# A change to a kernel

A Trainium2 kernel in raw Bass. Each change is traced through the code before it is run; then its result is given, and at the end why.

## The inputs

From the reference program:

~~~python
D_MODEL = 1024
BATCH = 1
SEQ = 256
DEPTH = 2
GRID_W = 64
CTX_LEN = 256
HEAD_DIM = 64
ROPE_THETA = 10000.0
NORM_EPS = 1e-6
Q_BLOCK = 128
NEG_INF = -1e30
ADA_CHUNKS = 6
NA_HEADS = 8
NA_WIN_H = 8
NA_WIN_W = 16
DIFF_HEADS = 4
DIFF_V_DIM = 2 * HEAD_DIM
GQA_Q_HEADS = 8
GQA_KV_HEADS = 2
GQA_GROUP = GQA_Q_HEADS // GQA_KV_HEADS
MLA_HEADS = 8
MLA_NOPE = 64
MLA_ROPE = 32
MLA_QK = MLA_NOPE + MLA_ROPE
MLA_V = 64
MLA_Q_RANK = 256
MLA_KV_RANK = 128
D_FF = 2816
N_EXPERTS = 8
TOP_K = 2
D_FF_EXPERT = 3584
MOE_BLOCK = 128
N_EVEN = (DEPTH + 1) // 2
N_ODD = DEPTH // 2
EVEN_COLS = (NA_HEADS * HEAD_DIM, NA_HEADS * HEAD_DIM, NA_HEADS * HEAD_DIM,
             DIFF_HEADS * 2 * HEAD_DIM, DIFF_HEADS * 2 * HEAD_DIM, DIFF_HEADS * DIFF_V_DIM)
ODD_COLS = (GQA_Q_HEADS * HEAD_DIM, GQA_KV_HEADS * HEAD_DIM, GQA_KV_HEADS * HEAD_DIM,
            MLA_Q_RANK, MLA_KV_RANK, MLA_ROPE)
EVEN_IN = sum(EVEN_COLS)
ODD_IN = sum(ODD_COLS)
~~~

The reference program's inputs, by name, type and shape:

~~~text
x: float32 [1, 256, 1024]
c: float32 [1, 1024]
ctx: float32 [1, 256, 1024]
c_ctx: float32 [1024]
ada_w: float32 [2, 1024, 6144]
ada_b: float32 [2, 6144]
norm1_g: float32 [2, 1024]
norm2_g: float32 [2, 1024]
ev_w_in: float32 [1, 1024, 3072]
ev_w_out: float32 [1, 1024, 1024]
na_q_g: float32 [1, 64]
na_k_g: float32 [1, 64]
na_rpb: float32 [1, 8, 15, 31]
diff_q_g: float32 [1, 64]
diff_k_g: float32 [1, 64]
diff_lq1: float32 [1, 64]
diff_lk1: float32 [1, 64]
diff_lq2: float32 [1, 64]
diff_lk2: float32 [1, 64]
diff_subln_g: float32 [1, 128]
ffn_w_gate: float32 [1, 1024, 2816]
ffn_w_up: float32 [1, 1024, 2816]
ffn_w_down: float32 [1, 2816, 1024]
od_w_in: float32 [1, 1024, 1184]
od_w_out: float32 [1, 1024, 1024]
gqa_q_g: float32 [1, 64]
gqa_k_g: float32 [1, 64]
mla_cq_g: float32 [1, 256]
mla_w_uq: float32 [1, 256, 768]
mla_ckv_g: float32 [1, 128]
mla_w_ukv: float32 [1, 128, 1024]
mla_q_g: float32 [1, 96]
mla_k_g: float32 [1, 96]
moe_router: float32 [1, 1024, 8]
moe_w1: float32 [1, 8, 1024, 3584]
moe_w3: float32 [1, 8, 1024, 3584]
moe_w2: float32 [1, 8, 3584, 1024]
~~~

## The kernel

This version passes the check below. Parts that the changes do not touch are left out, as marked.

~~~python
import math
from contextlib import ExitStack
import numpy as np
import concourse.bass as bass
from concourse import mybir
F32 = mybir.dt.float32
F32R = mybir.dt.float32r
I32 = mybir.dt.int32
ALU = mybir.AluOpType
ACT = mybir.ActivationFunctionType
AX = mybir.AxisListType
P = 128
D = 1024
KT = D // P
S_LAT = 256
S_ALL = 512
GRID_W = 64
# ... lines 18 to 27 left out
NE = 8
# ... lines 29 to 31 left out
CAP = 128
ROUNDS = -(-S_LAT // CAP)
LAM_INIT = 0.8 - 0.6 * math.exp(-0.3 * 0)
RING = 4
SLOT = 4096
# ... lines 37 to 63 left out
def rope_table(dim, tile):
    pos = np.arange(tile * P, tile * P + P)
# ... lines 66 to 74 left out
def shape_constants():
# ... lines 76 to 85 left out
    col = np.arange(GRID_W)
# ... lines 87 to 91 left out
class Chain:
    def __init__(self, eng, sem, reg=None, per=0):
        self.eng, self.sem, self.reg, self.per, self.n = eng, sem, reg, per, 0
    def after(self, ins):
        ins.then_inc(self.sem, 1)
        self.n += 1
        self.eng.wait_ge(self.sem, self.n if self.reg is None else self.reg * self.per + self.n)
def build_kernel(nc, a, out):
    with ExitStack() as ctx:
        def sb(name, shape, dt=F32):
            return ctx.enter_context(nc.sbuf_tensor(name, shape, dt))
        def sem(name):
            return ctx.enter_context(nc.semaphore(name))
        xT = sb("xT", [P, KT, S_ALL])
# ... lines 106 to 112 left out
        ada = sb("ada", [P, 2, 48, 2])
# ... lines 114 to 125 left out
        ring012 = sb("ring", [P, RING - 1, SLOT])
# ... lines 127 to 130 left out
        etab = sb("etab", [P, 3 * FU])
        with ExitStack() as early:
            ring3 = early.enter_context(nc.sbuf_tensor("ring3", [P, SLOT], F32))
            work = early.enter_context(nc.sbuf_tensor("work", [P, 16384], F32))
            hT = early.enter_context(nc.sbuf_tensor("hT", [P, KT, S_ALL], F32))
            scr = early.enter_context(nc.sbuf_tensor("scr", [P, 11, 512], F32))
        with ExitStack() as dense:
            dense.enter_context(nc.sbuf_tensor("ring3_kept", [P, SLOT], F32))
# ... lines 139 to 142 left out
            dense.enter_context(nc.sbuf_tensor("scr_kept", [P, 6, 512], F32))
            fsb = dense.enter_context(nc.sbuf_tensor("fsb", [P, FU], F32R))
        assert 16384 == (KT + 2 * HALF_T[0]) * S_ALL
        whi = sb("whi", [P, URING, UNIT], F32R)
        wlo = sb("wlo", [P, URING, UNIT], F32R)
# ... lines 148 to 158 stand in the diff
            return cst[:, o + lo:o + (w if hi is None else hi)]
        def vv(name):
            o, w = VEC_AT[name]
            return vec[:, o:o + w]
        ident = cv("ident")
        def rope_of(dim, tile):
            o = tile * 2 * dim
            n = "rope64" if dim == 64 else "rope32"
            return cv(n, o, o + dim), cv(n, o + dim, o + 2 * dim)
        def area(o, *dims):
            n = int(np.prod(dims))
            v = work[:, o:o + n]
# ... lines 171 to 179 left out
        QcT = area(0, 4, S_LAT)
        KcT = area(1024, 2, S_ALL)
        QdT = area(2048, 8, S_LAT)
# ... lines 183 to 185 left out
        cqT = area(10752, 2, S_LAT)
# ... lines 187 to 189 left out
        htok = btf[:, 0:2 * D].rearrange("p (a b) -> p a b", b=D)
        NI = ROUNDS * NE + 1
        def tail(o, *dims):
            n = int(np.prod(dims))
            v = btf[:, 2 * D + o:2 * D + o + n]
            if len(dims) == 2:
# ... lines 196 to 205 stand in the diff
        tn = [scr[:, 6 + i, :] for i in range(3)]
        acc = scr[:, 2:6, :]
# ... lines 208 to 218 left out
        for j in range(FT // 2):
            order += [("F0", j), ("A1", j)]
# ... lines 221 to 258 left out
        for nm in ("n00", "n01", "n10", "n11"):
# ... lines 260 to 262 left out
        for nm in ("L0", "L1", "UQ"):
            proj[nm] = {k: sem(f"proj{nm}_{k}") for k in
                        ("done", "squared", "reduced", "root", "taken", "normed", "rotated", "turned", "stored")}
        att = {}
        for nm in ("A0", "A1"):
            att[nm] = {k: sem(f"att{nm}_{k}") for k in
                       ("score", "max", "exp", "inverse", "scaled", "mixed", "turned", "copied", "pv", "out",
                        "osq", "ored", "oroot")}
        outp = {}
        for nm in ("O0", "O1"):
# ... lines 273 to 282 left out
        tok_rd = sem("expert_tokens_ready")
        rt_mm = sem("router_logits_done")
        rt_sel = sem("router_choice_ready")
        rt_ein = sem("router_exp_in")
# ... lines 287 to 300 stand in the diff
        m_silu = sem("expert_silu_ready")
        m_mul = sem("expert_hidden_ready")
        m_t = sem("expert_hidden_turned")
        m_hh = sem("expert_hidden_high_ready")
# ... lines 305 to 312 stand in the diff
                return 4 * j + (16 if j >= 6 else 0)
            return 24 + 4 * j + (20 if j >= 4 else 0)
        unit_src = []
        gate_at, up_at, down_at = {}, {}, {}
        for nm, js in (("F0", range(0, 6)), ("D0", range(0, 4)), ("F0", range(6, 11)), ("D0", range(4, 8))):
            for j in js:
                assert first_unit(nm, j) == len(unit_src)
                for q in range(2):
                    for z in range(2):
                        cs = slice(q * P, (q + 1) * P)
                        if nm == "F0":
# ... lines 324 to 349 left out
        for nm in ("O0", "O1"):
# ... lines 351 to 385 left out
        for c, t in [(0, 0), (0, 1)] + [(1, t) for t in range(4)] + [(2, t) for t in range(4)]:
# ... lines 387 to 400 left out
            elif c == 1:
# ... lines 402 to 409 left out
                if t < 2:
                    cq = tb[:, 256:512].unsqueeze(1)
                    un["groups"].append(dict(src=ps[b][:, 256:512].unsqueeze(1), sq=(256, 512), nh=1, hd=256,
                                             dst=cq, gain=vv("mla_cq_g"), outs=[cq], rope=None))
# ... lines 414 to 474 left out
        def att_plan(layer):
# ... lines 476 to 511 left out
            pairs = groups = banks = mixes = scales = 0
            for jb in jobs:
                jb["pair"], jb["group"], jb["banks0"] = pairs, groups, banks
                if jb["kind"] == "head":
# ... lines 516 to 518 left out
                banks += 2 if jb["kind"] == "head" else 1
                if jb["kind"] != "sub":
                    pairs += 1
                groups += jb["last"]
                jb["banks"], jb["mixes"], jb["scales"] = banks, mixes, scales
            by_pair = [jb for jb in jobs if jb["kind"] != "sub"]
            squares = sum(1 for jb in by_pair if jb["last"] and jb["kind"] == "diff")
            return dict(jobs=jobs, pairs=by_pair, squares=squares, outs=groups - squares, banks=banks)
        plans = {"A0": att_plan(0), "A1": att_plan(1)}
        LAG_TURN, LAG_PV = 2, 3
        NSTEP = {nm: len(pl["jobs"]) + LAG_PV + 1 for nm, pl in plans.items()}
        ROOT_STEP = 20
        def job_at(pl, i):
# ... lines 532 to 537 stand in the diff
            def load(g, dst, src, wait=True):
                if g >= RING and wait:
                    sp.wait_ge(*released[g - RING])
                sp.dma_start(dst, src).then_inc(slot_full[slot_of(g)], 16)
            def cols(w, c0, n):
                return w[:, c0:c0 + n].rearrange("(k p) n -> p k n", p=P)
            sp.dma_start(cond[:, :], a["cond"]).then_inc(s_cond, 16)
            sp.dma_start(xT[:, :, 0:S_LAT], a["xT"].rearrange("(k p) n -> p k n", p=P)).then_inc(s_x, 16)
            sp.dma_start(xT[:, :, S_LAT:S_ALL], a["ctxT"].rearrange("(k p) n -> p k n", p=P)).then_inc(s_x, 16)
# ... lines 547 to 553 stand in the diff
                    w, c0 = square[nm]
                    load(g, slot3(g, 512), cols(w, c0 + 512 * j, 512))
                elif nm == "F0":
                    load(g, slot3(g, 256)[:, 0:KT, :], cols(a["ffn_w_gate"], 256 * j, 256))
                    load(g, slot3(g, 256)[:, KT:2 * KT, :], cols(a["ffn_w_up"], 256 * j, 256), wait=False)
                elif nm == "D0":
                    r0 = (j // 4) * HALF_T[0] * P
                    rows = slice(r0, r0 + HALF_T[j // 4] * P)
# ... lines 562 to 568 left out
            def expert_chunk(e, c):
# ... lines 570 to 572 left out
                return m.rearrange("p (a b) -> p a b", b=D), w2[e, c - 14]
            def expert_load(e, c, sem_, value):
# ... lines 575 to 594 stand in the diff
            pool.memset(ones[:, :], 1.0).then_inc(s_ones, 1)
            rp = a["rpb"]
            pool.wait_ge(slot_full[3], 16)
            for rr in range(2):
                for h in range(8):
                    off = (h * RPB_DR + 1 - rr) * RPB_ROW + GRID_W - 1
                    pool.dma_start(bt[rr * 64:rr * 64 + 64, h, :, :],
                                   bass.AP(rp.tensor, off, [[2 * GRID_W - 2, 64], [RPB_ROW, 6], [1, 64]])).then_inc(s_bt, 16)
            pool.wait_ge(gain_rd, 1)
            def rotate(nm):
                s = proj[nm]
                for un in units[nm]:
# ... lines 607 to 612 left out
                    for gr in un["groups"]:
# ... lines 614 to 619 left out
                                ch.after(pool.tensor_tensor(o, gr["dst"], gb, ALU.mult))
# ... lines 621 to 623 left out
                            ch.after(pool.tensor_tensor(gr["dst"], gr["dst"], gb, ALU.mult))
# ... lines 625 to 632 left out
                        for c in range(2):
                            for ax in range(2):
                                ins = pool.tensor_tensor(b4[:, :, ax, c, :], x4[:, :, ax, 1 - c, :],
                                                         s4[:, ax, c, :].unsqueeze(1).to_broadcast([P, nh, q]), ALU.mult)
                        ch.after(ins)
                        for o in gr["outs"]:
                            ch.after(pool.tensor_tensor(o[:, :, r0:r0 + rl], va, vb, ALU.add))
                    pool.sem_inc(s["rotated"], 1)
            def att_pool(nm):
                s, pl = att[nm], plans[nm]
                for jb in pl["jobs"]:
                    if jb["kind"] != "head":
# ... lines 645 to 647 left out
                    for e in range(2):
                        c = (2 * i + e) % 64
                        pr = prob[2 * (i % 3) + e][:, 0:jb["nk"]]
# ... lines 651 to 663 stand in the diff
            act.dma_start(adab[:, :, :].rearrange("p a b -> p (a b)"), a["adab"]).then_inc(s_cst, 16)
            act.dma_start(ng[:, :, :, :].rearrange("p a b c -> p (a b c)"), a["ng"]).then_inc(s_cst, 16)
# ... lines 666 to 670 left out
            def root(nm, nt, summed=1):
                s = norm[nm]
                act.wait_ge(s["summed"], summed)
                act.activation(rt[:, 0:nt], ps[6][:, 0:nt], ACT.Sqrt, bias=eps[:, 0:1], scale=1.0 / D)\
                   .then_inc(s["root"], 1)
            def shift(nm, l, w, nt):
                s = norm[nm]
                n = 0
                for c in range(nt // S_LAT):
                    for k in range(KT):
                        n += 1
                        act.wait_ge(s["scaled"], n)
                        hv = hT[:, k, c * S_LAT:(c + 1) * S_LAT]
                        act.activation(hv, hv, ACT.Identity, bias=ada[:, l, 24 * w + k, c:c + 1])\
                           .then_inc(s["ready"], 1)
            def proj_act(nm):
# ... lines 687 to 706 left out
                def store(un):
                    v = un["v"]
                    act.wait_ge(s["turned"], v + 1)
                    bank = ps[4 + v % 2]
                    dst, rows = un["store"]
# ... lines 712 to 724 left out
            def att_act(nm):
                s, pl = att[nm], plans[nm]
                tiles = 0
                for i in range(NSTEP[nm]):
# ... lines 729 to 733 left out
                    if is_pair(jb):
                        n = jb["pair"]
                        for e in range(2):
                            c = (2 * n + e) % 64
                            act.wait_ge(s["max"], 2 * n + e + 1)
                            if n >= 3 and e == 0:
                                act.wait_ge(s["turned"], pl["pairs"][n - 3]["banks"])
# ... lines 741 to 744 left out
                    if jb is not None and jb["last"]:
# ... lines 746 to 753 left out
                        else:
                            act.activation(hT[:, 4 * jb["half"]:4 * jb["half"] + 4, t * P:(t + 1) * P],
                                           bank[:, :].rearrange("p (a b) -> p a b", b=P), ACT.Copy).then_inc(s["out"], 1)
                    jb = job_at(pl, i - LAG_TURN)
                    if jb is not None:
                        for e in range(2 if jb["kind"] == "head" else 1):
                            act.wait_ge(s["turned"], jb["banks0"] + e + 1)
# ... lines 761 to 771 left out
            for k in range(KT):
                if k >= 4:
                    act.wait_ge(norm["n00"]["summed"], k - 3)
                act.activation(sq[k % 4], xT[:, k, :], ACT.Square).then_inc(norm["n00"]["square"], 1)
            act.wait_ge(eps_set, 1)
            root("n00", S_ALL, KT)
            for j in range(4):
# ... lines 779 to 781 left out
                act.activation(adar[0:2, j % 2, :], ps[j % 2][0:2, :], ACT.Copy).then_inc(ada_row, 1)
# ... lines 783 to 788 left out
            def unit_high(u):
# ... lines 790 to 794 left out
                act.activation(unit_parts(u)[0], w, ACT.Copy).then_inc(f_hi, 1)
# ... lines 796 to 804 left out
            for u in range(UF, NUF + UF + 1):
                if u - UF - 1 in up_at:
                    f = up_at[u - UF - 1]
                    act.wait_ge(mul_rd, 2 + f + 1)
                    act.activation(hidh[:, kept(f), :], hbuf[f % 2], ACT.Copy).then_inc(f_hh, 1)
# ... lines 810 to 822 left out
            root("n11", S_LAT)
            shift("n11", 1, 1, S_LAT)
            for t in range(2):
                for hh in range(2):
                    act.wait_ge(tok_t, 2 * t + hh + 1)
                    act.activation(htok[:, t, hh * 512:(hh + 1) * 512], ps[2 * t + hh][:, :], ACT.Copy).then_inc(tok_rd, 1)
            act.wait_ge(rt_ein, 1)
# ... lines 830 to 836 stand in the diff
                    act.activation(xgr[:, 0, 4 * hh:4 * hh + 4, :], v3(ps[4 + hh][:, :], CAP), ACT.Copy)\
# ... lines 838 to 843 stand in the diff
                for h in range(NU):
                    if h == 3:
# ... lines 846 to 851 left out
                    if h % 4 == 2 and 0 <= j < 7:
                        act.wait_ge(m_t, n * 7 + (j + 1))
                        act.activation(hidr[:, 0, QF * j:QF * j + QF, :], v3(ps[2 + j % 2][:, :], CAP), ACT.Copy)\
# ... lines 855 to 859 left out
                        act.wait_ge(mslot_full[c % MRING], n * 112 + 16 * (c // MRING + 1))
                    act.wait_ge(m_pe, n * NU + (h + 1))
# ... lines 862 to 867 stand in the diff
            dve.memset(eps[:, :], EPS).then_inc(eps_set, 1)
            dve.wait_ge(s_cst, 80)
            for n in ("na_q_g", "diff_q_g", "gqa_q_g"):
                dve.tensor_scalar(vv(n), vv(n), HD ** -0.5, None, ALU.mult)
            dve.tensor_scalar(vv("mla_q_g"), vv("mla_q_g"), float(MLA_QK) ** -0.5, None, ALU.mult)
            dve.tensor_scalar(vv("diff_subln_g"), vv("diff_subln_g"), 1.0 - LAM_INIT, None, ALU.mult).then_inc(gain_rd, 1)
            dots = tn[2]
            ch.after(dve.tensor_tensor(dots[:, 0:64], vv("diff_lq1"), vv("diff_lk1"), ALU.mult))
            ch.after(dve.tensor_tensor(dots[:, 64:128], vv("diff_lq2"), vv("diff_lk2"), ALU.mult))
            dve.tensor_reduce(lamt[:, 0:2], v3(dots[:, 0:128], 64), AX.X, ALU.add).then_inc(lam_in, 1)
            def lam_dve():
                dve.wait_ge(lam_ex, 1)
                ch.after(dve.tensor_tensor(lamt[:, 4:5], lamt[:, 3:4], lamt[:, 2:3], ALU.subtract))
                ch.after(dve.tensor_scalar(lamt[:, 5:6], lamt[:, 4:5], -LAM_INIT, None, ALU.add))
            def bias_dve():
                dve.wait_ge(s_bt, 16 * 16)
                btv = bt[:, :, :, :].rearrange("p h u c -> p (h u) c")
                ch.after(dve.tensor_tensor(btv, btv, cv("mask").unsqueeze(1).to_broadcast([P, 48, GRID_W]), ALU.add))
            adam = ada[:, :, :, :].rearrange("p l m c -> p (l m) c")
            adabm = adab[:, :, :].rearrange("p l m -> p (l m)")
            def acc_step(g, par, nq, k, q, base):
# ... lines 889 to 892 left out
                col = scond[:, 2 * k + q:2 * k + q + 1]
# ... lines 894 to 902 left out
            def acc_take(n, m, nq):
                dve.wait_ge(sum_rd, n + 1)
                ms = slice(m, m + 4)
                dve.tensor_tensor(adam[:, ms, 0:nq], ps[6 + n % 2][:, 0:8].rearrange("p (m c) -> p m c", c=2)[:, :, 0:nq],
                                  adabm[:, ms].unsqueeze(2).to_broadcast([P, 4, nq]), ALU.add).then_inc(take_rd, 1)
# ... lines 908 to 914 left out
            def norm_dve(nm, l, w, nt):
# ... lines 916 to 918 left out
                for c in range(nt // S_LAT):
                    for k in range(KT):
                        tc = slice(c * S_LAT, (c + 1) * S_LAT)
                        dve.scalar_tensor_tensor(out=hT[:, k, tc], in0=xT[:, k, tc], scalar=amod[:, l, w, k, c:c + 1],
                                                 in1=rstd[:, tc], op0=ALU.mult, op1=ALU.mult).then_inc(s["scaled"], 1)
            def proj_dve(nm, between=lambda x: None):
# ... lines 925 to 947 left out
                def second(un):
# ... lines 949 to 952 left out
                    if v >= 3:
                        dve.wait_ge(s["turned"], v - 2)
                    o = 0
                    for gr in un["groups"]:
                        ins = dve.tensor_tensor(gr["dst"], gr["src"],
                                                rs8[:, v % 4, o:o + gr["nh"]].unsqueeze(2)
                                                .to_broadcast([P, gr["nh"], gr["hd"]]), ALU.mult)
# ... lines 960 to 962 left out
                            ins = dve.tensor_tensor(gr["dst"], gr["dst"],
                                                    gr["gain"].unsqueeze(1).to_broadcast([P, gr["nh"], gr["hd"]]), ALU.mult)
                    ins.then_inc(s["normed" if un.get("assembled") else "taken"], 1)
                pend = None
                for x, un in enumerate(us):
                    ahead = pend is not None and bool(pend.get("assembled"))
# ... lines 969 to 981 left out
            def att_dve(nm):
                s, pl = att[nm], plans[nm]
                for i in range(NSTEP[nm] + 1):
# ... lines 985 to 997 left out
                    if is_pair(jb):
# ... lines 999 to 1004 left out
                        else:
# ... lines 1006 to 1010 left out
                            dve.scalar_tensor_tensor(out=p1, in0=p1, scalar=rsum[:, c + 1:c + 2], in1=p0,
                                                     op0=ALU.mult, op1=ALU.add).then_inc(s["mixed"], 1)
                    elif jb is not None:
# ... lines 1014 to 1017 left out
                        dve.tensor_tensor(o3, o3, vv("diff_subln_g").unsqueeze(1).to_broadcast([P, 4, P]),
                                          ALU.mult).then_inc(s["mixed"], 1)
                    jb = job_at(pl, i - LAG_PV - 1)
                    if jb is not None and jb["last"] and jb["kind"] == "diff":
# ... lines 1022 to 1024 left out
                        dve.tensor_reduce(ssf[:, 4 * t:4 * t + 4], v3(osq, P), AX.X, ALU.add).then_inc(s["ored"], 1)
# ... lines 1026 to 1053 left out
            dve.tensor_tensor(adam[:, 0:16, :], ps[7][:, 0:32].rearrange("p (m c) -> p m c", c=2),
                              adabm[:, 0:16].unsqueeze(2).to_broadcast([P, 16, 2]), ALU.add).then_inc(ada_rd, 1)
# ... lines 1056 to 1095 left out
            dve.sem_inc(mul_rd, 2)
# ... lines 1097 to 1117 left out
            for u in range(UF, NUF + UF + 1):
                if u - UF - 1 in up_at:
# ... lines 1120 to 1124 left out
                    dve.tensor_tensor(hbuf[f % 2], sq[f % 2], ps[2 * (f % 2) + 1][:, :], ALU.mult).then_inc(mul_rd, 1)
# ... lines 1126 to 1157 left out
            def R(i):
                return ro[:, i, :, :]
            def B(ap):
                return ap.unsqueeze(2).to_broadcast([P, 2, NE])
            col = [ro[:, 16 + i, 0, 0:2] for i in range(8)]
            rank = cv("rank").unsqueeze(1).to_broadcast([P, 2, NE])
            dve.wait_ge(rt_mm, 1)
            ch.after(dve.tensor_copy(R(0), ps[5][:, 0:2 * NE].rearrange("p (t e) -> p t e", e=NE)))
            def best(src, eq, one, m):
                ch.after(dve.tensor_reduce(m, src, AX.X, ALU.max))
                ch.after(dve.tensor_tensor(eq, src, B(m), ALU.is_equal))
                ch.after(dve.tensor_tensor(eq, eq, rank, ALU.mult))
                ch.after(dve.tensor_reduce(col[7], eq, AX.X, ALU.max))
                ch.after(dve.tensor_tensor(one, eq, B(col[7]), ALU.is_equal))
            best(R(0), R(1), R(2), col[0])
            ch.after(dve.scalar_tensor_tensor(out=R(3), in0=R(2), scalar=-3e38, in1=R(0), op0=ALU.mult, op1=ALU.add))
            best(R(3), R(1), R(4), col[1])
            dve.tensor_tensor(R(5), R(2), R(4), ALU.add).then_inc(rt_sel, 1)
            dve.tensor_tensor(ro[:, 7, 0, 0:2], col[1], col[0], ALU.subtract).then_inc(rt_ein, 1)
            dve.wait_ge(rt_ex, 1)
# ... lines 1178 to 1215 stand in the diff
                    dve.tensor_tensor(xgr[:, 1, 4 * hh:4 * hh + 4, :], v3(ps[4 + hh][:, :], CAP),
# ... lines 1217 to 1240 stand in the diff
                        dve.tensor_tensor(hidtok[:, j % 2, :], sg[:, j % 2, :], ps[5 + 2 * (j % 2)][:, :], ALU.mult)\
                           .then_inc(m_mul, 1)
                    j = (h - 10) // 4
                    if h % 4 == 2 and 0 <= j < 7:
                        dve.wait_ge(m_hh, n * 7 + (j + 1))
# ... lines 1246 to 1266 stand in the diff
                pe.wait_ge(slot_full[slot_of(g)], 16 * loads_upto(g))
            def norm_pe(nm, nt, total):
                s = norm[nm]
                pe.wait_ge(s["square"], 1)
                pe.matmul(ps[6][:, 0:nt], ones[:, :], total[:, 0:nt], start=True, stop=True).then_inc(s["summed"], 1)
            def ada_first():
                def turn(j):
                    pe.wait_ge(ada_row, j + 1)
                    for q in range(4):
                        c = 2 * (4 * j + q)
                        ins = pe.transpose(ps[7][:, c:c + 2], adar[0:2, j % 2, q * P:(q + 1) * P], ident[0:2, 0:2])
# ... lines 1278 to 1292 left out
            def ada_sum(n, par, nq, i=None):
                pe.wait_ge(acc_rd, n + 1 if i is None else i * 2 + (n + 1))
# ... lines 1295 to 1300 left out
            def proj_pe(nm, between=lambda x: None):
                s, us = proj[nm], units[nm]
                def turn(un):
# ... lines 1304 to 1310 left out
                    ins.then_inc(s["turned"], 1)
# ... lines 1312 to 1327 left out
            def att_pe(nm):
                s, pl = att[nm], plans[nm]
                for i in range(NSTEP[nm]):
# ... lines 1331 to 1339 left out
                    if is_pair(jb):
                        n, g = jb["pair"], jb["group"]
                        bank = ps[6 + g % 2]
                        pe.wait_ge(s["copied"], jb["banks"])
# ... lines 1344 to 1361 left out
                    if jb is not None:
                        pe.wait_ge(s["copied"], jb["banks0"])
                        for e in range(2 if jb["kind"] == "head" else 1):
# ... lines 1365 to 1375 left out
                            ins.then_inc(s["turned"], 1)
            def out_pe(nm, an, nt):
                s = outp[nm]
                pe.wait_ge(att[an]["out"], plans[an]["outs"])
                pe.wait_ge(att[an]["copied"], plans[an]["banks"])
# ... lines 1381 to 1413 left out
            def gate_up(c, nq, i=None):
                for q in range(2):
                    f = 2 * c + q
                    pe.wait_ge(mul_rd, f + 1 if i is None else i * 4 + (f + 1))
                    for z in range(2):
                        u = first_unit("F0", c) + 2 * q + z
                        pe.wait_ge(f_lo, u + 1 if i is None else i * 8 + (u + 1))
# ... lines 1421 to 1468 left out
            for t in range(2):
                for k in range(KT):
                    pe.matmul(ps[5][:, t * NE:(t + 1) * NE], hT[:, k, t * P:(t + 1) * P], rtr[:, k, :],
                              start=(k == 0), stop=(k == KT - 1)) if not (t == 1 and k == KT - 1) else \
                        pe.matmul(ps[5][:, t * NE:(t + 1) * NE], hT[:, k, t * P:(t + 1) * P], rtr[:, k, :],
                                  start=False, stop=True).then_inc(rt_mm, 1)
            for t in range(2):
                for hh in range(2):
                    for q in range(4):
                        ins = pe.transpose(ps[2 * t + hh][:, q * P:(q + 1) * P],
                                           hT[:, 4 * hh + q, t * P:(t + 1) * P], ident)
                    ins.then_inc(tok_t, 1)
            pe.wait_ge(rt_sel, 1)
            up = cv("upper")
            ch0, ch1 = ro[:, 5, 0, :], ro[:, 5, 1, :]
            pe.matmul(ps[4][:, 0:NE], up, ch0, start=True, stop=True)
            pe.matmul(ps[4][:, NE:2 * NE], ones[:, :], ch0, start=True, stop=False)
            pe.matmul(ps[4][:, NE:2 * NE], up, ch1, start=False, stop=True)
            pe.matmul(ps[4][:, 2 * NE:3 * NE], ones[:, :], ch0, start=True, stop=False)
            pe.matmul(ps[4][:, 2 * NE:3 * NE], ones[:, :], ch1, start=False, stop=True).then_inc(rt_pos, 1)
            pe.wait_ge(tok_rd, 4)
# ... lines 1490 to 1497 stand in the diff
                        for t in range(2):
# ... lines 1499 to 1515 stand in the diff
                    hi, lo = whi[:, h % URING, :], wlo[:, h % URING, :]
                    if h == 0:
                        pe.wait_ge(m_xl, n * 2 + 2)
                    pe.wait_ge(m_lo, n * NU + (h + 1))
                    if c < 14:
# ... lines 1521 to 1524 left out
                        for k in range(4):
                            kk = 4 * half + k
                            ws = slice(k * 512, (k + 1) * 512)
                            pe.matmul(bank[:, :], xgr[:, 0, kk, :], hi[:, ws], start=(kk == 0), stop=False)
                            pe.matmul(bank[:, :], xgr[:, 0, kk, :], lo[:, ws], start=False, stop=False)
                            ins = pe.matmul(bank[:, :], xgr[:, 1, kk, :], hi[:, ws], start=False, stop=(kk == KT - 1))
                        ins.then_inc(m_pe, 1)
# ... lines 1532 to 1538 stand in the diff
                            f = QF * j + 2 * half + q
                            for z in range(2):
                                ws = slice(q * D + z * 512, q * D + z * 512 + 512)
                                pe.matmul(ps[z][:, :], hidr[:, 0, f, :], hi[:, ws], start=(f == 0), stop=False)
                                pe.matmul(ps[z][:, :], hidr[:, 0, f, :], lo[:, ws], start=False, stop=False)
# ... lines 1544 to 1563 stand in the diff
                                               ident)
# ... lines 1565 to 1572 stand in the diff
    x = {k: np.asarray(v) for k, v in inputs.items()}
    def tiles(v):
        v = v.reshape(v.shape[:-1] + (v.shape[-1] // P, P))
        return np.moveaxis(v, -1, 0)
    rpb = np.zeros((8, RPB_DR, 2 * GRID_W - 1), np.float32)
# ... lines 1578 to 1580 left out
    arrays = {
        "xT": x["x"][0].T, "ctxT": x["ctx"][0].T,
# ... lines 1583 to 1602 left out
~~~

## The check

Each version is built for the chip and then run in the instruction-level simulator with its race detector on. The run must end, and the outputs must be finite and agree with the reference within bounds. A version can fail by a data race, a semaphore race, a deadlock, NaN or inf, wrong values, a read of memory that it has not written, or a refusal by the build. The simulator fills memory that was never written with NaN and refuses most reads of bytes that still belong to an earlier tile.

## Change 1, to the kernel above

~~~diff
--- before.py
+++ after.py
@@ -148,11 +148,13 @@
         hidr = sb("hidr", [P, 2, FTE, CAP], F32R)
         xgr = sb("xgr", [P, 2, KT, CAP], F32R)
         ytok = sb("ytok", [P, D])
-        pgT = sb("pgT", [P, S_LAT])
+        xtok = sb("xtok", [P, D])
         hidtok = sb("hidtok", [P, 2, QF * P])
         sg = sb("sg", [P, 2, QF * P])
         sel = sb("sel", [P, 2, CAP])
-        gsel = sb("gsel", [P, 2, CAP])
+        slot_i = sb("slot_i", [P, 2, 2], I32)
+        xs = nc.dram_tensor("expert_tokens", ((ROUNDS * NE + 1) * CAP, D), F32, kind="Internal").ap()
+        ys = nc.dram_tensor("expert_outputs", (ROUNDS * NE * CAP, D), F32, kind="Internal").ap()
         ps = [ctx.enter_context(nc.psum_tensor(f"ps{b}", [P, 512], F32)) for b in range(8)]
         def cv(name, lo=0, hi=None):
             o, w = CST_AT[name]
@@ -196,10 +198,9 @@
                 return v.rearrange("p (a b) -> p a b", b=dims[1])
             return v.rearrange("p (a b c) -> p a b c", b=dims[1], c=dims[2])
         ro = tail(0, 24, 2, NE)
-        posr = tail(384, 2, NI)
-        gat = tail(384 + 2 * NI, 2, NI)
-        chs = tail(384 + 4 * NI, 2, NI)
-        kn = tail(384 + 6 * NI, 3, P)
+        kn = tail(384, 3, P)
+        zeros = work[:, 15360:16384]
+        pick = [[ring012[:, 0, (2 * c + t) * D:(2 * c + t + 1) * D] for t in range(2)] for c in range(2)]
         mslot = [ring012[:, i, :] for i in (1, 2, 0)]
         sq = [scr[:, i, :] for i in range(4)]
         rt, rstd = scr[:, 4, :], scr[:, 5, :]
@@ -287,14 +288,22 @@
         rt_ex = sem("router_exp_ready")
         rt_pos = sem("router_positions_done")
         items_rd = sem("item_count_ready")
-        m_init = sem("expert_buffers_cleared")
+        z_set = sem("zeros_set")
+        s_zero = sem("item_rows_cleared")
+        idx_rd = sem("item_rows_ready")
+        xs_rd = sem("token_rows_stored")
+        x_full = sem("expert_tokens_loaded")
+        y_st = sem("expert_output_stored")
+        y_last = sem("last_expert_output_stored")
+        pick_rd = [sem(f"choices_loaded{t}") for t in range(2)]
+        c_first = sem("first_choice_scaled")
+        c_both = sem("choices_summed")
+        c_turn = sem("choices_turned")
+        c_add = sem("choices_added")
         m_sel = sem("expert_select_ready")
         m_gat = sem("expert_gathered")
         m_xh = sem("expert_tokens_high_ready")
         m_xl = sem("expert_tokens_low_ready")
-        m_gsel = sem("expert_gates_ready")
-        m_pgt = sem("expert_gates_turned")
-        m_pg = sem("expert_gates_copied")
         m_hi = sem("unit_high_ready")
         m_lo = sem("unit_low_ready")
         m_pe = sem("unit_used")
@@ -305,8 +314,6 @@
         m_hl = sem("expert_hidden_low_ready")
         m_ya = sem("expert_sum_copied_by_act")
         m_yb = sem("expert_sum_copied_by_dve")
-        m_sc = sem("expert_scattered")
-        m_add = sem("expert_added")
         s_out = sem("output_stored")
         def first_unit(nm, j):
             if nm == "F0":
@@ -532,6 +539,8 @@
             return pl["jobs"][i] if 0 <= i < len(pl["jobs"]) else None
         def is_pair(jb):
             return jb is not None and jb["kind"] != "sub"
+        def gate_of(c, t):
+            return ro[:, 19 + c, 0, t:t + 1]
         block = ctx.enter_context(nc.Block())
         @block.sync
         def _(sp):
@@ -547,7 +556,15 @@
             square = {"A0a": (a["ada_w"][0], 0), "A0b": (a["ada_w"][0], 2048), "A1": (a["ada_w"][1], 0),
                       "W0": (a["ev_w_in"], 0), "O0": (a["ev_w_out"], 0), "W1": (a["od_w_in"], 0),
                       "O1": (a["od_w_out"], 0)}
+            xs_rows = xs.rearrange("(n p) d -> p n d", p=P)
             for g, (nm, j) in enumerate(order):
+                if nm == "F0" and 2 <= j <= 4:
+                    n0, n1 = ((0, 6), (6, 12), (12, NI))[j - 2]
+                    sp.wait_ge(z_set, 1)
+                    sp.dma_start(xs_rows[:, n0:n1, :], zeros.unsqueeze(1).to_broadcast([P, n1 - n0, D])).then_inc(s_zero, 16)
+                if (nm, j) == ("F0", 5):
+                    sp.dma_start(ys[NE * CAP:, :].rearrange("(n p) d -> p n d", p=P),
+                                 zeros.unsqueeze(1).to_broadcast([P, NE, D])).then_inc(s_zero, 16)
                 if (nm, j) == ("W1", 2):
                     load(g, rslot(g)[:, 0:KT * 160].rearrange("p (a b) -> p a b", b=160), cols(a["od_w_in"], 1024, 160))
                 elif nm in square:
@@ -575,20 +592,37 @@
                 sp.wait_ge(sem_, value)
                 dst, src = expert_chunk(e, c)
                 sp.dma_start(dst, src).then_inc(mslot_full[c % MRING], 16)
+            sp.sem_inc(y_st, 32)
             for c in range(MCH):
                 if c < MRING:
                     expert_load(0, c, *released[PRE - 1 - (3, 2, 0)[c]])
                 else:
                     expert_load(0, c, m_lo, 2 * (c - MRING) + 2)
+                if c == 12:
+                    sp.wait_ge(xs_rd, 64)
+                    sp.wait_ge(m_gat, 2)
+                    sp.dma_start(xtok[:, :], xs[CAP:2 * CAP, :]).then_inc(x_full, 16)
             sp.wait_ge(items_rd, 1)
             total = sp.value_load(nit[0:1, 0:1], min_val=NE, max_val=NE * ROUNDS)
             with sp.Fori(1, total) as n:
                 e = n % NE
                 for c in range(MCH):
                     expert_load(e, c, m_lo, n * NU + 2 * (c - MRING) + 2)
-            sp.wait_ge(m_add, total + 1)
-            sp.dma_start(out.rearrange("(k p) n -> p k n", p=P), xT[:, :, 0:S_LAT]).then_inc(s_out, 16)
-            sp.wait_ge(s_out, 16)
+                    if c == 5:
+                        sp.wait_ge(m_ya, n + 1)
+                        sp.wait_ge(m_yb, n + 1)
+                        sp.dma_start(ys[bass.ds((n - 1) * CAP, CAP), :], ytok[:, :]).then_inc(y_st, 16)
+                    if c == 12:
+                        sp.wait_ge(m_gat, n * 2 + 2)
+                        sp.dma_start(xtok[:, :], xs[bass.ds((n + 1) * CAP, CAP), :]).then_inc(x_full, 16)
+            sp.wait_ge(m_ya, total + 1)
+            sp.wait_ge(m_yb, total + 1)
+            sp.dma_start(ys[bass.ds((total - 1) * CAP, CAP), :], ytok[:, :]).then_inc(y_last, 16)
+            outk = out.rearrange("(k p) n -> p k n", p=P)
+            for i in range(4):
+                sp.wait_ge(c_add, i + 1)
+                sp.dma_start(outk[:, 2 * i:2 * i + 2, :], xT[:, 2 * i:2 * i + 2, 0:S_LAT]).then_inc(s_out, 16)
+            sp.wait_ge(s_out, 64)
         @block.gpsimd
         def _(pool):
             ch = Chain(pool, p_step)
@@ -651,13 +685,30 @@
                         pool.tensor_scalar(pr, pr, rsum[:, c:c + 1], 1.0, ALU.mult, ALU.mult).then_inc(s["scaled"], 1)
             rotate("L0")
             att_pool("A0")
+            pool.wait_ge(att["A0"]["turned"], plans["A0"]["banks"])
+            pool.memset(zeros, 0.0).then_inc(z_set, 1)
             for f in range(FT):
                 pool.wait_ge(f_hh, f + 1)
+                if f == 10:
+                    pool.wait_ge(s_zero, 64)
                 pool.tensor_tensor(hidl[:, kept(f), :], hbuf[f % 2], hidh[:, kept(f), :].bitcast(F32), ALU.subtract)\
                     .then_inc(f_hl, 1)
             rotate("L1")
             rotate("UQ")
             att_pool("A1")
+            pool.wait_ge(tok_rd, 4)
+            pool.wait_ge(s_zero, 64)
+            pool.wait_ge(idx_rd, 1)
+            for t in range(2):
+                for c in range(2):
+                    pool.indirect_dma_start(xs, bass.IndirectOffsetOnAxis(ap=slot_i[:, c, t:t + 1], axis=0),
+                                            htok[:, t, :], None).then_inc(xs_rd, 16)
+            pool.wait_ge(y_last, 16)
+            for t in range(2):
+                for c in range(2):
+                    pool.indirect_dma_start(pick[c][t], None, ys,
+                                            bass.IndirectOffsetOnAxis(ap=slot_i[:, c, t:t + 1], axis=0))\
+                        .then_inc(pick_rd[t], 16)
         @block.scalar
         def _(act):
             ch = Chain(act, a_step)
@@ -830,7 +881,6 @@
             act.activation(ro[:, 8, 0, 0:2], ro[:, 7, 0, 0:2], ACT.Exp).then_inc(rt_ex, 1)
             act.wait_ge(items_rd, 1)
             total = act.value_load(nit[0:1, 0:1], min_val=NE, max_val=NE * ROUNDS)
-            act.wait_ge(m_init, 1)
             def tokens_high(n):
                 for hh in range(2):
                     act.wait_ge(m_gat, hh + 1 if n is None else n * 2 + (hh + 1))
@@ -838,6 +888,7 @@
                        .then_inc(m_xh, 1)
             def sum_copy(n):
                 act.wait_ge(m_pe, n * NU + URING)
+                act.wait_ge(y_st, n * 16 + 16)
                 act.activation(ytok[:, 0:512], ps[0][:, :], ACT.Copy).then_inc(m_ya, 1)
             tokens_high(None)
             with act.Fori(0, total) as n:
@@ -862,6 +913,9 @@
                     act.activation(whi[:, h % URING, :], mslot[(h // 2) % MRING][:, (h % 2) * UNIT:(h % 2 + 1) * UNIT],
                                    ACT.Copy).then_inc(m_hi, 1)
             sum_copy(total)
+            for t in range(2):
+                act.wait_ge(pick_rd[t], 32)
+                act.activation(pick[0][t], pick[0][t], ACT.Copy, scale=gate_of(0, t)).then_inc(c_first, 1)
         @block.vector
         def _(dve):
             ch = Chain(dve, d_step)
@@ -1178,38 +1232,29 @@
             ch.after(dve.tensor_scalar(col[2], ro[:, 8, 0, 0:2], 1.0, None, ALU.add))
             ch.after(dve.reciprocal(col[3], col[2]))
             ch.after(dve.tensor_tensor(col[4], col[3], ro[:, 8, 0, 0:2], ALU.mult))
-            ch.after(dve.tensor_tensor(R(9), R(2), B(col[3]), ALU.mult))
-            ch.after(dve.tensor_tensor(R(10), R(4), B(col[4]), ALU.mult))
-            ch.after(dve.tensor_tensor(R(11), R(9), R(10), ALU.add))
             dve.wait_ge(rt_pos, 1)
-            dve.memset(posr[:, :, NI - 1:NI], 0.0)
-            dve.memset(gat[:, :, NI - 1:NI], 0.0)
-            dve.memset(chs[:, :, NI - 1:NI], 0.0)
-            for r in range(ROUNDS):
-                rs = slice(r * NE, (r + 1) * NE)
-                dve.tensor_scalar(posr[:, :, rs], ps[4][:, 0:2 * NE].rearrange("p (t e) -> p t e", e=NE),
-                                  -float(r * CAP), None, ALU.add)
-                dve.tensor_copy(gat[:, :, rs], R(11))
-                dve.tensor_copy(chs[:, :, rs], R(5))
+            pos = ps[4][:, 0:2 * NE].rearrange("p (t e) -> p t e", e=NE)
+            first = ro[:, 23, 0, 0:2]
+            ch.after(dve.tensor_copy(first, pos[:, :, 0]))
+            for t in range(2):
+                ins = dve.tensor_scalar(sel[:, t, :], cv("iota"), first[:, t:t + 1], R(5)[:, t, 0:1],
+                                        ALU.is_equal, ALU.mult)
+            ins.then_inc(m_sel, 1)
+            dve.tensor_scalar(R(12), pos, float(CAP), float((NE - 1) * CAP), ALU.is_ge, ALU.mult)
+            ch.after(dve.scalar_tensor_tensor(out=R(13), in0=rank, scalar=-float(CAP), in1=pos, op0=ALU.mult, op1=ALU.add))
+            ch.after(dve.tensor_tensor(R(13), R(12), R(13), ALU.add))
+            dve.tensor_tensor(R(14), R(13), R(2), ALU.mult)
+            ch.after(dve.tensor_tensor(R(15), R(13), R(4), ALU.mult))
+            dve.tensor_reduce(ro[:, 22, 0, 0:2], R(14), AX.X, ALU.add)
+            ch.after(dve.tensor_reduce(ro[:, 22, 1, 0:2], R(15), AX.X, ALU.add))
+            dve.tensor_scalar(slot_i[:, :, :], ro[:, 22, :, 0:2], float(NE * CAP), None, ALU.add).then_inc(idx_rd, 1)
             ch.after(dve.reduce_max(col[5][:, 0:1], ps[4][:, 2 * NE:3 * NE], AX.X))
             ch.after(dve.tensor_scalar(col[5][:, 1:2], col[5][:, 0:1], float(CAP), float(NE), ALU.is_gt, ALU.mult))
             assert ROUNDS == 2
             dve.tensor_scalar(nit[:, 0:1], col[5][:, 1:2], float(NE), None, ALU.add).then_inc(items_rd, 1)
             dve.wait_ge(items_rd, 1)
             total = dve.value_load(nit[0:1, 0:1], min_val=NE, max_val=NE * ROUNDS)
-            pf = posr[:, :, :].rearrange("p t n -> p (t n)")
-            gf = gat[:, :, :].rearrange("p t n -> p (t n)")
-            cf = chs[:, :, :].rearrange("p t n -> p (t n)")
-            dve.memset(ps[0][:, :], 0.0)
-            dve.memset(ps[1][:, :], 0.0)
-            dve.memset(pgT[:, :], 0.0).then_inc(m_init, 1)
             dve.sem_inc(m_mul, 2)
-            def choose(dst, m, table):
-                for t in range(2):
-                    pc = pf[:, t * NI:t * NI + 1] if m is None else pf[:, bass.ds(m + t * NI, 1)]
-                    tc = table[:, t * NI:t * NI + 1] if m is None else table[:, bass.ds(m + t * NI, 1)]
-                    ins = dve.tensor_scalar(dst[:, t, :], cv("iota"), pc, tc, ALU.is_equal, ALU.mult)
-                return ins
             def tokens_low(n):
                 for hh in range(2):
                     dve.wait_ge(m_xh, hh + 1 if n is None else n * 2 + (hh + 1))
@@ -1217,24 +1262,13 @@
                                       xgr[:, 0, 4 * hh:4 * hh + 4, :].bitcast(F32), ALU.subtract).then_inc(m_xl, 1)
             def sum_copy(n):
                 dve.wait_ge(m_pe, n * NU + URING)
+                dve.wait_ge(y_st, n * 16 + 16)
                 dve.tensor_copy(ytok[:, 512:1024], ps[1][:, :]).then_inc(m_yb, 1)
-            def add(n, i):
-                dve.wait_ge(m_sc, n * 4 + (i + 1))
-                for q in range(2):
-                    d = 2 * i + q
-                    ins = dve.scalar_tensor_tensor(out=xT[:, d, 0:S_LAT], in0=ps[i][:, q * S_LAT:(q + 1) * S_LAT],
-                                                   scalar=ada[:, 1, 40 + d, 0:1], in1=xT[:, d, 0:S_LAT],
-                                                   op0=ALU.mult, op1=ALU.add)
-                if i == 3:
-                    ins.then_inc(m_add, 1)
-            choose(sel, None, cf).then_inc(m_sel, 1)
             tokens_low(None)
             with dve.Fori(0, total) as n:
                 for h in range(NU):
                     if h == 3:
                         sum_copy(n)
-                    if 5 <= h < 9:
-                        add(n, h - 5)
                     j = (h - 6) // 4
                     if h % 4 == 2 and 0 <= j < 7:
                         dve.wait_ge(m_silu, n * 7 + (j + 1))
@@ -1246,21 +1280,24 @@
                         hs = slice(QF * j, QF * j + QF)
                         dve.tensor_tensor(hidr[:, 1, hs, :], v3(ps[2 + j % 2][:, :], CAP),
                                           hidr[:, 0, hs, :].bitcast(F32), ALU.subtract).then_inc(m_hl, 1)
-                    if h == 9:
-                        choose(gsel, n, gf).then_inc(m_gsel, 1)
-                    if h == 17:
-                        dve.wait_ge(m_pgt, n + 1)
-                        dve.tensor_copy(pgT[:, :], ps[0][:, 0:S_LAT]).then_inc(m_pg, 1)
-                    if h == 29:
-                        choose(sel, n + 1, cf).then_inc(m_sel, 1)
                     if h == 37:
                         tokens_low(n + 1)
                     dve.wait_ge(m_hi, n * NU + (h + 1))
                     dve.tensor_tensor(wlo[:, h % URING, :], mslot[(h // 2) % MRING][:, (h % 2) * UNIT:(h % 2 + 1) * UNIT],
                                       whi[:, h % URING, :].bitcast(F32), ALU.subtract).then_inc(m_lo, 1)
             sum_copy(total)
-            for i in range(4):
-                add(total, i)
+            for t in range(2):
+                dve.wait_ge(pick_rd[t], 32)
+                dve.wait_ge(c_first, t + 1)
+                dve.scalar_tensor_tensor(out=pick[1][t], in0=pick[1][t], scalar=gate_of(1, t), in1=pick[0][t],
+                                         op0=ALU.mult, op1=ALU.add).then_inc(c_both, 1)
+            for d in range(KT):
+                dve.wait_ge(c_turn, KT + (d | 1) + 1)
+                ins = dve.scalar_tensor_tensor(out=xT[:, d, 0:S_LAT], in0=ps[d // 2][:, (d % 2) * S_LAT:(d % 2 + 1) * S_LAT],
+                                               scalar=ada[:, 1, 40 + d, 0:1], in1=xT[:, d, 0:S_LAT],
+                                               op0=ALU.mult, op1=ALU.add)
+                if d % 2 == 1:
+                    ins.then_inc(c_add, 1)
         @block.tensor
         def _(pe):
             def arrived(g):
@@ -1490,8 +1527,8 @@
             pe.wait_ge(items_rd, 1)
             total = pe.value_load(nit[0:1, 0:1], min_val=NE, max_val=NE * ROUNDS)
             pe.sem_inc(m_pe, URING)
-            def gather(n):
-                pe.wait_ge(m_sel, 1 if n is None else n + 1)
+            def gather_first():
+                pe.wait_ge(m_sel, 1)
                 for hh in range(2):
                     for q in range(4):
                         d = 4 * hh + q
@@ -1499,17 +1536,14 @@
                             ins = pe.matmul(ps[4 + hh][:, q * CAP:(q + 1) * CAP], htok[:, t, d * P:(d + 1) * P],
                                             sel[:, t, :], start=(t == 0), stop=(t == 1))
                     ins.then_inc(m_gat, 1)
-            def scatter(n):
-                for d in range(KT):
-                    if d == 0:
-                        pe.wait_ge(m_ya, n + 1)
-                        pe.wait_ge(m_yb, n + 1)
-                    ins = pe.matmul(ps[d // 2][:, (d % 2) * S_LAT:(d % 2 + 1) * S_LAT],
-                                    ytok[:, d * P:(d + 1) * P], pgT[:, :], start=True, stop=True)
-                    if d % 2 == 1:
-                        ins.then_inc(m_sc, 1)
-            gather(None)
-            pe.wait_ge(m_init, 1)
+            def turn_tokens(n):
+                pe.wait_ge(x_full, n * 16 + 16)
+                for hh in range(2):
+                    for q in range(4):
+                        d = 4 * hh + q
+                        ins = pe.transpose(ps[4 + hh][:, q * CAP:(q + 1) * CAP], xtok[:, d * P:(d + 1) * P], ident)
+                    ins.then_inc(m_gat, 1)
+            gather_first()
             with pe.Fori(0, total) as n:
                 for h in range(NU):
                     c, half = h // 2, h % 2
@@ -1532,7 +1566,8 @@
                     else:
                         j = c - 14
                         if h == 28:
-                            pe.wait_ge(m_pg, n + 1)
+                            pe.wait_ge(m_ya, n + 1)
+                            pe.wait_ge(m_yb, n + 1)
                         if half == 0:
                             pe.wait_ge(m_hl, n * 7 + (j + 1))
                         for q in range(2):
@@ -1544,20 +1579,10 @@
                                 ins = pe.matmul(ps[z][:, :], hidr[:, 1, f, :], hi[:, ws], start=False,
                                                 stop=(f == FTE - 1))
                         ins.then_inc(m_pe, 1)
-                    if h == 1:
-                        scatter(n)
-                    if h == 12:
-                        pe.wait_ge(m_gsel, n + 1)
-                        pe.wait_ge(m_add, n + 1)
-                        for t in range(2):
-                            ins = pe.transpose(ps[0][:, t * P:(t + 1) * P], gsel[:, t, :], ident)
-                        ins.then_inc(m_pgt, 1)
                     j = (h - 6) // 4
                     if h % 4 == 2 and 0 <= j < 7:
                         pe.wait_ge(m_mul, n * 7 + (j + 3))
-                        if j < 2:
-                            pe.wait_ge(m_add, n + 1)
-                        else:
+                        if j >= 2:
                             pe.wait_ge(m_hl, n * 7 + (j - 1))
                         for q in range(QF):
                             ins = pe.transpose(ps[2 + j % 2][:, q * P:(q + 1) * P], hidtok[:, j % 2, q * P:(q + 1) * P],
@@ -1565,8 +1590,15 @@
                         ins.then_inc(m_t, 1)
                     if h == 32:
                         pe.wait_ge(m_mul, n * 7 + 9)
-                        gather(n + 1)
-            scatter(total)
+                        turn_tokens(n)
+            for t in range(2):
+                pe.wait_ge(c_both, t + 1)
+                if t == 0:
+                    pe.wait_ge(m_ya, total + 1)
+                    pe.wait_ge(m_yb, total + 1)
+                for d in range(KT):
+                    o = (d % 2) * S_LAT + t * P
+                    pe.transpose(ps[d // 2][:, o:o + P], pick[1][t][:, d * P:(d + 1) * P], ident).then_inc(c_turn, 1)
 def kernel(**inputs):
     import concourse.bacc as _bacc
     from concourse.bass_utils import run_bass_kernel_spmd as _run
~~~

### Trace

**Step 1. The hunks in order.**
- Buffers: `pgT` and `gsel` go. `xtok` [128,1024] and `slot_i` I32 [128,2,2] come in, with DRAM `xs` (17·128 rows) and `ys` (16·128 rows).
- Views: `posr`, `gat` and `chs` go, and `kn` moves to tail offset 384. `zeros` is `work[:, 15360:16384]`, and `pick` is four 1024-column pieces of `ring012[:, 0]`.
- Semaphores: six go and thirteen come.
- `gate_of` reads `ro` rows 19 and 20.
- SP: zero fills at F0 2 to 5, `xtok` loads, `ytok` stores, and output in four parts.
- Pool: memset of `zeros`, four indirect scatters, four indirect gathers.
- ACT, DVE: `y_st` waits, slot arithmetic, final scaling and sum. `choose` and `add` go.
- PE: `turn_tokens` replaces later gathers, `scatter` and the gate transpose go, and final transposes use banks 0 to 3.

**Step 2. Zero fill.** The blocks (0,6), (6,12), (12,17) cover all 17 of `xs`, and the fourth DMA covers `ys` rows 1024 to 2047. That makes 4·16 = 64 on `s_zero`, and every reader waits for the full 64. Source and destination shapes are both [128, n, 1024].

Can Pool overwrite `zeros` too early? The assert gives 16384 = (8 + 2·12)·512. If `hidl` ends the `work` range, its tiles 10 and 11 are columns 15360 to 16383, and `if f == 10: pool.wait_ge(s_zero, 64)` sits exactly there. The dense allocation lines are left out, as is what A0 keeps in those columns. The `turned` wait covers probability tiles if that is what they are.

**Step 3. Can the new SP wait deadlock?** SP waits for `z_set` before loading F0 2. `z_set` needs only A0 attention. The printed part of the order is F0 j, A1 j, so F0 2 would need the release of F0 0 anyway. At f=10 Pool needs the fourth fill, issued before the load of F0 5. Reaching it needs only releases of earlier slots. No cycle appears.

**Step 4. Slot index.** R(12) is [pos≥128]·896. R(13) is pos − 128·rank + R(12). After the one-hot sum, 1024 is added. With rank = 8−e (its constant line is left out, but `best` needs positive descending values) the row is 128e + pos, or 128(e+8) + pos − 128 for overflow. For e=3, pos=130: 130−640+896+1024 = 1410 = 11·128+2, which is item 11, slot 2. All values are small integers, exact in fp32.

R(12), R(14) and the first reduction have no chain of their own. Each is followed by a chained DVE instruction before its reader. The Trainium skill's PSUM page calls the VectorE queue strict FIFO, so the chain's completion covers the unchained one before it. `first` reuses `col[7]` after both `best` calls, and row 22 is the unused `col[6]`. The STT has one PSUM operand, which is legal.

**Step 5. Bank 4.** DVE reads `pos` and the counts there, and `gather_first` overwrites it. PE waits for `items_rd`, which follows the last bank-4 read, a chained `reduce_max`. Item 0 needs pos in 0..127 and R(5) of expert 0, which the two `sel` instructions use, with `m_sel` on the later one.

**Step 6. Scatter.** Pool waits for `tok_rd` 4, `s_zero` 64 and `idx_rd` 1. A token's two experts differ and positions are unique per expert, so no row repeats within or across the four DMAs. The DMA page's duplicate-index warning is therefore not met. The four are mutually unordered but touch disjoint rows. Whether the detector counts real rows or the whole `xs` is not visible here. Readers wait for `xs_rd` 64, the full total.

**Step 7. `xtok`.** The prologue load gives `x_full` 16, and `turn_tokens(0)` waits 16 and raises `m_gat` to 4. At n=1 SP waits 4, loads item 2, reaches 32, and `turn_tokens(1)` waits 32. The last trip with total=16 loads rows 2048 to 2175, block 16, which was zeroed. SP at c=12 is issued after units 24 and 25 are fetched, and PE needs it at h=32. SP's `m_gat` wait is met by the previous item, so no cycle. The transposes give d on partitions and slots on columns, like the matmul gather.

**Step 8. `ytok`.** `y_st` starts at 32. `sum_copy(0)` waits 16, `sum_copy(1)` waits 32. SP at n=1 waits `m_ya` 2 and `m_yb` 2, then stores item 0 and makes 48, which `sum_copy(2)` requires. For total=8 there are 7 loop stores: 32+112 = 144 = 8·16+16. Could a DMA increment meet the 32 wait? The first store comes only after both engines have passed it.

At n=0 the copy reads banks 0 and 1 without the old memset. The token transposes filled both, `tok_rd` 4 reached PE before `sem_inc(m_pe, URING)`, and trip 0's copy is never stored.

**Step 9. Waits removed with the blocks.** Banks 0 and 1 before h=28 are now guarded by `m_ya`, `m_yb` n+1. Banks 2 and 3 at j<2 lost `m_add`. The scatter that needed it is gone, and the prior item's reads are closed by PE's `m_hl` n·7+7 at its last down chunk. For item 0, `tok_rd` 4 closes them. The removed `m_init` guarded only removed memsets.

**Step 10. `ys` and `pick`.** All earlier stores are complete before `sum_copy(total)`, hence before the `y_last` DMA. Pool's wait for `y_last` 16 thus covers every store. Items 0 to 7 are always stored and rows above are zeroed, so no gather hits unwritten rows. WAW between zero fill and stores is ordered through `s_zero`, `xs_rd`, then SP. `ring012[:, 0]` takes expert chunks until the last unit; `m_pe` at its final value implies `m_hi` and `m_lo` are done, so the gathers may overwrite it.

**Step 11. Combining.** `gate_of(0)` is 1/(1+e) and `gate_of(1)` is e/(1+e), matching R(2) and R(4). `pick_rd[t]` waits 32, the full count of two DMAs. The ScalarE page lists a pointer scale as an ACTIVATE operand. PE transposes t=0 then t=1. DVE for d=0 waits `c_turn` 10, eight plus two, so bank 0 is finished; for d=7 it waits 16. PE writes only later banks meanwhile. `c_add` reaches 4, and SP's `s_out` 64 is full.

**Step 12. Space and aliasing.** Net growth is 4096+16−2048 = 2064 bytes per partition. These tensors follow the closed `early` and `dense` stacks, so offsets shift over dead `hT` and `scr`. `sel` and `slot_i` are written after `rt_pos`, behind PE's last `hT` read. The total cannot be formed, nor can the semaphore count, which grows by seven.

**Step 13. Weighing.** No fault follows from the printed lines. The riskiest new accesses are the indirect DMAs into and out of DRAM: `xs_rd` 64 closes the scatters, and the gathers start only after `y_last` 16. Doubt remains over the detector's view of the concurrent scatters and over the unseen layout under `zeros`. The forecast is a pass.

Verdict before the run: it passes the check (chance of passing: 77 in 100).

### Result

The version passed the check. It also gave the right result on a Trainium2 chip.

## Why change 1 passed

A near version failed with a data race:

~~~text
PsumBankConflict: PSUM bank conflict (core 0): DVE READ(ps0) and the earlier PE WRITE(ps0) both use PSUM bank 0, partitions 0-31, and nothing orders them: the earlier instruction is PE instruction #7362 and engine DVE is only synchronized with PE instructions through #7361.
Prior Instruction I-8698 :  PE Matmult out=[dt.float32@ps0_set+384:[[512, 128], [1, 128]]] in=[dt.float32@cst_set:[[840, 128], [1, 128]], dt.float32@ring_set+3200:[[12288, 128], [1, 128]]] start_tensor_calc=True stop_tensor_calc=True is_transpose=True tile_size=(128, 128) tile_position=(0, 0)  update:S[choices_turned]++1
[cut]
~~~

From that version to this one:

~~~diff
--- before.py
+++ after.py
@@ -290,5 +290,5 @@
         items_rd = sem("item_count_ready")
         z_set = sem("zeros_set")
-        s_zero = sem("token_rows_cleared")
+        s_zero = sem("item_rows_cleared")
         idx_rd = sem("item_rows_ready")
         xs_rd = sem("token_rows_stored")
@@ -563,4 +563,7 @@
                     sp.wait_ge(z_set, 1)
                     sp.dma_start(xs_rows[:, n0:n1, :], zeros.unsqueeze(1).to_broadcast([P, n1 - n0, D])).then_inc(s_zero, 16)
+                if (nm, j) == ("F0", 5):
+                    sp.dma_start(ys[NE * CAP:, :].rearrange("(n p) d -> p n d", p=P),
+                                 zeros.unsqueeze(1).to_broadcast([P, NE, D])).then_inc(s_zero, 16)
                 if (nm, j) == ("W1", 2):
                     load(g, rslot(g)[:, 0:KT * 160].rearrange("p (a b) -> p a b", b=160), cols(a["od_w_in"], 1024, 160))
@@ -613,5 +616,4 @@
                         sp.wait_ge(m_gat, n * 2 + 2)
                         sp.dma_start(xtok[:, :], xs[bass.ds((n + 1) * CAP, CAP), :]).then_inc(x_full, 16)
-            sp.wait_ge(y_st, total * 16 + 16)
             sp.wait_ge(m_ya, total + 1)
             sp.wait_ge(m_yb, total + 1)
@@ -689,5 +691,5 @@
                 pool.wait_ge(f_hh, f + 1)
                 if f == 10:
-                    pool.wait_ge(s_zero, 48)
+                    pool.wait_ge(s_zero, 64)
                 pool.tensor_tensor(hidl[:, kept(f), :], hbuf[f % 2], hidh[:, kept(f), :].bitcast(F32), ALU.subtract)\
                     .then_inc(f_hl, 1)
@@ -696,5 +698,5 @@
             att_pool("A1")
             pool.wait_ge(tok_rd, 4)
-            pool.wait_ge(s_zero, 48)
+            pool.wait_ge(s_zero, 64)
             pool.wait_ge(idx_rd, 1)
             for t in range(2):
@@ -1291,5 +1293,5 @@
                                          op0=ALU.mult, op1=ALU.add).then_inc(c_both, 1)
             for d in range(KT):
-                dve.wait_ge(c_turn, KT + d + 1)
+                dve.wait_ge(c_turn, KT + (d | 1) + 1)
                 ins = dve.scalar_tensor_tensor(out=xT[:, d, 0:S_LAT], in0=ps[d // 2][:, (d % 2) * S_LAT:(d % 2 + 1) * S_LAT],
                                                scalar=ada[:, 1, 40 + d, 0:1], in1=xT[:, d, 0:S_LAT],
~~~

The tightest place is the final sum. PE puts two transposed chunks in each bank: `o = (d % 2) * S_LAT + t * P` in `ps[d // 2]`. Each transpose raises `c_turn` by 1, so the second pass (t=1) finishes chunk d at 8+d+1. DVE may read bank 0 only when d=0 and d=1 are both finished, at 10.

`dve.wait_ge(c_turn, KT + (d | 1) + 1)` gives 10 for d=0 and 1, 12 for d=2 and 3, and 16 for d=6 and 7. PE is then writing later banks only.

The near version waited for `KT + d + 1`, which is 9 for d=0. That covers chunk 0's own columns but not the next transpose into the same bank. The message names that write: `ps0_set+384` is 256+128, so d=1, t=1. The source `ring_set+3200` is 3072+128, the d=1 part of `pick[1][1]`. DVE was synchronized through #7361 and the conflicting write is #7362.

The deciding rule is in the PSUM skill page and the message alike: two engines are kept apart by bank and 32-partition quadrant, not by address. Disjoint columns do not help. The page also reports wrong data from colliding reads on trn2. The near version on a chip: not run.

The trace in hindsight. The forecast was right. Step 11 decided it: "DVE for d=0 waits `c_turn` 10, eight plus two, so bank 0 is finished", and 16 for d=7 recounts correctly. Step 13 named the indirect DMAs as riskiest, while the near version broke at the wait of step 11. Step 2 left the columns under `zeros` to unprinted lines, step 4 the values of `rank`, and step 12 the space and semaphore totals. The pass settles these for the checked run, and also the doubt of step 6 about four unordered scatters into `xs`. The overflow items were argued from the code; whether the test's routing reached them is not shown.

To carry over. When one engine drains PSUM banks that another fills in several pieces, check that each wait counts the last write into the whole bank, not only the write of the columns about to be read.
